# A change to a kernel

A Trainium2 kernel in raw Bass. Each change is traced through the code before it is run; then its result is given, and at the end why.

## The inputs

From the reference program:

~~~python
D_MODEL = 1024
BATCH = 1
SEQ = 128
DEPTH = 2
DEC_BATCH = 1
DEC_SEQ = 512
PAST_LEN = 128
GRID_W = 64
MIX_W = D_MODEL
HALF_W = MIX_W // 2
CONV_CH = HALF_W
CONV_K = 31
DIFF_HEADS = 4
DIFF_DH = HALF_W // (2 * DIFF_HEADS)
QK_W = DIFF_HEADS * 2 * DIFF_DH
AX_DIM = DIFF_DH // 2
ROPE_BASE = 10000.0
POOL_WINDOWS = (2, 4, 8, 16)
POOL_CH = HALF_W
POOL_GC = POOL_CH // len(POOL_WINDOWS)
SCONV_CH = HALF_W
SCONV_K = 3
N_GROUPS = 4
EXPERTS_PER_GROUP = 8
N_EXPERTS = N_GROUPS * EXPERTS_PER_GROUP
TOP_K = 2
EXPERT_HIDDEN = D_MODEL // 2
MOE_BLOCK = 128
Q_BLOCK = 128
N_EVEN = (DEPTH + 1) // 2
N_ODD = DEPTH // 2
N_ATTN_LAYERS = N_EVEN
EVEN_IN = 2 * CONV_CH + 3 * QK_W
ODD_IN = POOL_CH + 3 * SCONV_CH
EPS = 1e-6
kernel_name = 'hybrid_prefix_diffusion_step'
~~~

The reference program's inputs, by name, type and shape:

~~~text
x_prompt: float32 [1, 128, 1024]
x_sample: float32 [1, 512, 1024]
cache_k: float32 [1, 1, 128, 4, 2, 64]
cache_v: float32 [1, 1, 128, 4, 128]
c: float32 [1, 1024]
c_ctx: float32 [1024]
w_ada: float32 [2, 1024, 6144]
b_ada: float32 [2, 6144]
g_norm1: float32 [2, 1024]
g_norm2: float32 [2, 1024]
g_final: float32 [1024]
w_in_e: float32 [1, 1024, 2560]
conv_a_w: float32 [1, 31, 512]
conv_a_b: float32 [1, 512]
ln_a_g: float32 [1, 512]
ln_a_b: float32 [1, 512]
lam_q1: float32 [1, 64]
lam_k1: float32 [1, 64]
lam_q2: float32 [1, 64]
lam_k2: float32 [1, 64]
subln_g: float32 [1, 128]
w_out_e: float32 [1, 1024, 1024]
w_in_o: float32 [1, 1024, 2048]
pool_w: float32 [1, 4, 128, 128]
pool_scale: float32 [1, 512]
conv_d_w: float32 [1, 3, 512]
w_out_o: float32 [1, 1024, 1024]
w_router_g: float32 [2, 1024, 4]
b_router_g: float32 [2, 4]
w_router_e: float32 [2, 4, 1024, 8]
b_router_e: float32 [2, 4, 8]
w_gate: float32 [2, 32, 1024, 512]
w_up: float32 [2, 32, 1024, 512]
w_down: float32 [2, 32, 512, 1024]
~~~

## The kernel

This version passes the check below. Parts that the changes do not touch are left out, as marked.

~~~python
import math
from contextlib import ExitStack
import numpy as np
import concourse.bass as bass
from concourse import mybir
D, TOK, NT, DC = 1024, 640, 5, 8
NS, NP = 512, 128
HALF, HC = 512, 4
HEADS, DH, PAST = 4, 64, 128
TAPS, GRID_W, AX = 31, 64, 32
NG, EPG = 4, 8
NE = NG * EPG
CAP = 64
# ... lines 14 to 20 left out
SLOT = 4096
WINDOWS = (2, 4, 8, 16)
def shape_constants():
# ... lines 24 to 27 left out
    ang = np.concatenate([ar, ar, ac, ac], axis=1).T
    ang = np.concatenate([ang, ang], axis=0).astype(np.float32)
    rot = np.zeros((128, 128), np.float32)
# ... lines 31 to 35 left out
    strict = np.triu(np.ones((128, 128), np.float32), 1)
    pick = np.zeros((128, 4), np.float32)
# ... lines 38 to 44 stand in the diff
        cut = w / (np.minimum(p + w // 2 - 1, NP - 1) - np.maximum(p - w // 2, 0) + 1)
        edges[g, 0], edges[g, 1] = cut[:8], cut[-8:]
# ... lines 47 to 56 left out
def build(nc, a, out):
    f32, i32 = mybir.dt.float32, mybir.dt.int32
    ALU, ACT, AX_X = mybir.AluOpType, mybir.ActivationFunctionType, mybir.AxisListType.X
# ... lines 60 to 62 left out
    with ctx:
        def sb(name, cols, dt=f32):
            return ctx.enter_context(nc.sbuf_tensor(name, [128, cols], dt))
        X = sb("x_residual", NT * D)[:, :].rearrange("p (t d) -> p t d", t=NT)
        BC = sb("gates_by_token", 4 * D)[:, :].rearrange("p (q c d) -> p q c d", q=2, c=2)
# ... lines 68 to 75 stand in the diff
        iota = {}
        for n, w in (("g", NG), ("e", EPG), ("E", NE), ("c", 2 * CAP), ("b", NBLK), ("o", OVER), ("m", MORE)):
# ... lines 78 to 85 left out
        g_n1T = P1[:, 0:16].rearrange("p (l k) -> p l k", l=2)
        conv_bT, ln_gT, ln_bT, pool_sT = (P1[:, 16 + 4 * i:20 + 4 * i] for i in range(4))
# ... lines 88 to 91 left out
        MOD = sb("modulation_T", 2 * 32)[:, :].rearrange("p (l s c) -> p l c s", l=2, s=2)
        SC1 = sb("scale1_T", 32)[:, :].rearrange("p (l k s) -> p l k s", l=2, k=8)
# ... lines 94 to 103 left out
        oss, orstd = small[:, 20:40], small[:, 40:60]
# ... lines 105 to 116 left out
        def slot(s):
            return RING[:, s * SLOT:(s + 1) * SLOT]
        free45 = RING[:, 4 * SLOT:6 * SLOT]
        hT = scr(0, DC * TOK).rearrange("p (k t) -> p k t", k=DC)
# ... lines 121 to 127 stand in the diff
        qT = scr(5120, HC * TOK).rearrange("p (h t) -> p h t", h=HC)
        kT = scr(7680, HC * TOK).rearrange("p (h t) -> p h t", h=HC)
        V = scr(10240, NT * HALF).rearrange("p (t n) -> p t n", t=NT)
        KC = scr(12800, HALF)
        kcT = scr(13312, HALF).rearrange("p (h t) -> p h t", h=HC)
# ... lines 133 to 136 left out
        LAMV = scr(5120, 4 * DH)
        UP = free45[:, 0:HC * UPW].rearrange("p (j w) -> p j w", j=HC)
# ... lines 139 to 147 stand in the diff
        XPW = 8 * 3 + TOK
        TPW = 3 + TOK
        XP = scr(5120, XPW)
# ... lines 151 to 174 left out
        RT = 12800
# ... lines 176 to 178 left out
        A_, B_, C_, D_ = range(4)
# ... lines 180 to 186 left out
        def sig(name, *at):
            key = "_".join([name, *map(str, at)])
            if key not in sems:
                sems[key] = ctx.enter_context(nc.semaphore(key))
            return sems[key]
        slot_full = [sig("slot_full", s) for s in range(6)]
        psum_ready = [sig("psum_ready", p) for p in range(4)]
        psum_taken = [sig("psum_taken", p) for p in range(4)]
        def ada(l, c):
            return ("ada", l, c), a["w_ada"][l].rearrange("(k p) n -> p k n", p=128)[:, :, c * 512:(c + 1) * 512]
# ... lines 197 to 214 stand in the diff
        for n in range(2):
            last_product[("out_e", n)] = ("out", 0, NT - 1, n)
# ... lines 217 to 228 left out
        def page(eng, name):
            s, n = page_at[name]
            eng.wait_ge(slot_full[s], 16 * n)
            return slot(s).rearrange("p (k n) -> p k n", k=DC)
        uses, count = {}, [0] * 4
        def put(pair, *name):
            uses[name] = (pair, count[pair])
            count[pair] += 1
        def put_ab(names):
            for i, n in enumerate(names):
                put(i % 2, *n)
        UNITS = [(t, h) for t in range(4) for h in range(HEADS)] + [(4, h) for h in range(HEADS)]
# ... lines 241 to 251 stand in the diff
                if c > 4:
# ... lines 253 to 274 stand in the diff
        def put_tail(l):
            for t in range(NT):
# ... lines 277 to 303 left out
        def fill(eng, *name):
            p, n = uses[name]
            if n:
                eng.wait_ge(psum_taken[p], n)
            return PB[p]
        def filled(ins, *name):
            ins.then_inc(psum_ready[uses[name][0]], 1)
        def take(eng, *name):
            p, n = uses[name]
            eng.wait_ge(psum_ready[p], n + 1)
            return PB[p]
        def took(ins, *name):
            ins.then_inc(psum_taken[uses[name][0]], 1)
# ... lines 317 to 319 left out
        def after(eng, *name):
            p, n = uses[name]
            eng.wait_ge(psum_taken[p], n + 1)
        def chain(eng, name):
            s, n = sig(name), [0]
            def link(ins):
                ins.then_inc(s, 1)
                n[0] += 1
                eng.wait_ge(s, n[0])
            return link
        def cond_of(t):
            return 0 if t < 4 else 1
# ... lines 332 to 343 stand in the diff
            for l in range(2):
                for i, (_, name, src, s, before) in enumerate(p for p in plan if p[0] == l):
                    if l == 1 and i == 3:
                        sp.wait_ge(sig("experts_done", 0), 1)
                        for t in range(NT):
                            expert_rows(0, t)
                    if before == "expert":
# ... lines 351 to 366 stand in the diff
                    return w[bass.ds(e, 1)].rearrange("a (h p c) n -> p (a h) (c n)", h=2, p=128)
# ... lines 368 to 392 left out
                with nc.Fori(0, OVER // 2, engines=(SP,)) as it:
                    for par in range(2):
                        i = 2 * it + par
                        with sp.If(nb > i):
# ... lines 397 to 399 left out
                            sp.dma_start(gate_slot(3 * par + 1), gate_page(wu, e)).then_inc(sig("more_up", l, par), 16)
                            sp.wait_ge(sig("down_done", l), i + (NE - 1))
                            sp.dma_start(gate_slot(3 * par + 2), down_page(e)).then_inc(sig("more_down", l, par), 16)
                sp.wait_ge(sig("down_done", l), nb + NE)
            sp.wait_ge(sig("experts_done", 1), 1)
            for t in range(NT):
                expert_rows(1, t)
        @block.gpsimd
# ... lines 408 to 413 stand in the diff
                if c in (8, 9):
# ... lines 415 to 417 left out
                pool.dma_start(mod_dram[l, :, c * 512:(c + 1) * 512], MROW[c % 2]).then_inc(sig("rows_stored", c % 2), 16)
# ... lines 419 to 424 left out
            for j in range(HC):
# ... lines 426 to 428 left out
                pool.tensor_tensor(UP[:, j, 30 + NS:30 + TOK], GA[:, NS:], SG[:, NS:], ALU.mult).then_inc(sig("u_ready"), 1)
                if j:
# ... lines 431 to 441 stand in the diff
                    pool.memset(GW[:, 3072:4096], 0.0).then_inc(sig("starts_zero"), 1)
                    for at in (0, 8 + NS, 16 + TOK):
# ... lines 444 to 503 left out
                pool.sem_inc(sig("experts_done", l), 1)
                for t in range(NT):
                    pool.wait_ge(sig("y_gated"), NT * l + t + 1)
                    pool.tensor_tensor(X[:, t, :], X[:, t, :], YB[t][:, 0:D], ALU.add).then_inc(sig("combined", l), 1)
        @block.scalar
        def _(act):
            link = chain(act, "act_step")
# ... lines 511 to 517 stand in the diff
            for dst, parts in ((rows1, [a["g_norm1"].rearrange("l (c p) -> (l c) p", p=128),
# ... lines 519 to 522 left out
                at = 0
                for src in parts:
                    m = src.shape[0]
                    act.dma_start(dst[at:at + m, :], src).then_inc(sig("params_loaded"), 16)
                    at += m
                    n += 1
# ... lines 529 to 534 stand in the diff
                for l in range(2):
                    act.dma_start(WR[:, l, :, 0:NG], a["w_router_g"][l].rearrange("(p k) g -> p k g", k=DC)).then_inc(sig("tables_loaded"), 16)
                    for g in range(NG):
                        act.dma_start(WR[:, l, :, NG + g * EPG:NG + (g + 1) * EPG],
                                      a["w_router_e"][l, g].rearrange("(p k) e -> p k e", k=DC)).then_inc(sig("tables_loaded"), 16)
                    act.dma_start(BR[:, l, 0:NG], a["b_router_g"][l].partition_broadcast(128)).then_inc(sig("tables_loaded"), 16)
                    act.dma_start(BR[:, l, NG:36], a["b_router_e"][l].rearrange("g e -> (g e)").partition_broadcast(128)).then_inc(sig("tables_loaded"), 16)
                act.dma_start(KC, a["cache_k"].rearrange("b l t h c d -> (b l t) (h c d)")).then_inc(sig("cache_loaded"), 16)
                act.dma_start(VC, a["cache_v"].rearrange("b l t h c -> (b l t) (h c)")).then_inc(sig("cache_loaded"), 16)
            def norm_tile(t, junk):
                n = NORM[0]
                NORM[0] += 1
                act.activation(junk, X[:, t, :], ACT.Square, accum_out=ssq[:, t:t + 1]).then_inc(sig("squares_done"), 1)
                act.wait_ge(sig("mean_square"), n + 1)
                act.activation(rstd[:, t:t + 1], rstd[:, t:t + 1], ACT.Sqrt).then_inc(sig("root_done"), 1)
            NORM = [0]
# ... lines 551 to 566 stand in the diff
                for c in pages:
                    p = take(act, "adaT", l, c)
                    took(act.activation(MOD[:, l, 4 * c:4 * c + 4, :], p[:, 0:8].rearrange("p (m s) -> p m s", s=2), ACT.Copy), "adaT", l, c)
            def modulation_row(l, c, n):
                p = take(act, "row", l, c)
                if n // 2:
                    act.wait_ge(sig("rows_stored", c % 2), 16 * (n // 2))
# ... lines 574 to 665 left out
            for name, dst in (("q", qT), ("k", kT)):
                for j in range(HC):
                    p = take(act, name, j)
# ... lines 669 to 705 stand in the diff
                    take(act, "s", u, c)
# ... lines 707 to 709 left out
                    took(act.activation(PR[:, u % 2, c, 0:w], PB[uses[("s", u, c)][0]][:, 0:w], ACT.Exp, bias=snb[:, u % 2, c:c + 1],
                                        scale=DH ** -0.5, accum_out=sl[:, u % 2, c:c + 1]), "s", u, c)
            def turned(u):
                w = NS + PAST if UNITS[u][0] < 4 else NP
                p = take(act, "aT", u)
# ... lines 715 to 728 stand in the diff
            act.activation(orstd, orstd, ACT.Sqrt).then_inc(sig("o_root"), 1)
# ... lines 730 to 781 left out
        def _(dve):
            link = chain(dve, "vector_step")
            tt, ts, stt = dve.tensor_tensor, dve.tensor_scalar, dve.scalar_tensor_tensor
# ... lines 785 to 787 left out
            took(dve.tensor_copy(condT[:, :, 0:2], p[:, 0:16].rearrange("p (s k) -> p k s", s=2)), "cond")
# ... lines 789 to 805 stand in the diff
                NORM[0] += 1
                dve.wait_ge(sig("squares_done"), NORM[0])
                ts(rstd[:, t:t + 1], ssq[:, t:t + 1], 1.0 / D, EPS, ALU.mult, ALU.add).then_inc(sig("mean_square"), 1)
                dve.wait_ge(sig("root_done"), NORM[0])
                link(dve.reciprocal(rstd[:, t:t + 1], rstd[:, t:t + 1]))
            def normed(l):
                for t in range(NT):
                    inverse_root(t)
# ... lines 814 to 821 stand in the diff
            def tail(l):
                dve.wait_ge(sig("rows_back", 2), 32 * (l + 1))
                for t in range(NT):
                    for n in range(2):
                        p = take(dve, "out", l, t, n)
                        cols = slice(n * 512, (n + 1) * 512)
# ... lines 828 to 837 left out
            def routing(l):
                at = [RT + 25]
                dve.wait_ge(sig("tables_loaded"), 16 * 17)
                def tmp(*shape):
# ... lines 842 to 847 left out
                        v = v.rearrange("p (a b c) -> p a b c", a=shape[0], b=shape[1])
# ... lines 849 to 855 stand in the diff
                gl = LG[:, :, 0:NG]
# ... lines 857 to 979 left out
            for i in (1, 2, 3):
                after(dve, "par", i)
            ts(sub2, sublnT, 1.0 - LAM_INIT, None, ALU.mult).then_inc(sig("subln_ready"), 1)
# ... lines 983 to 991 stand in the diff
            link(tt(lv[:, :, 0, :], lv[:, :, 0, :], lv[:, :, 1, :], ALU.mult))
            dve.tensor_reduce(lam2, lv[:, :, 0, :], AX_X, ALU.add).then_inc(sig("lam_dots"), 1)
# ... lines 994 to 996 left out
            for j in range(HC):
                dve.wait_ge(sig("u_ready"), j + 1)
                ts(UO[:, j, :], UP[:, j, 0:UOW], conv_wT[:, 0, j:j + 1], conv_bT[:, j:j + 1], ALU.mult, ALU.add).then_inc(sig("conv_step", j), 1)
                for tap in range(1, TAPS):
                    dve.wait_ge(sig("conv_step", j), tap)
                    stt(UO[:, j, :], UP[:, j, tap:tap + UOW], conv_wT[:, tap, j:j + 1], UO[:, j, :], ALU.mult, ALU.add).then_inc(sig("conv_step", j), 1)
                    if (j, tap) in CONV_ADA:
                        rows_summed(0, CONV_ADA[(j, tap)])
# ... lines 1005 to 1010 stand in the diff
                p = take(dve, "rot", name, j)
                if n >= 2:
                    dve.wait_ge(sig("roped"), n - 1)
                took(tt(RQ[n % 2], p[:, 0:NS], sin, ALU.mult), "rot", name, j)
# ... lines 1015 to 1035 stand in the diff
                    p = take(dve, "s", u, c)
                    link(dve.tensor_reduce(smx[:, u % 2, c:c + 1], p[:, 0:w], AX_X, ALU.max))
# ... lines 1038 to 1051 left out
            NU = len(UNITS)
            for i in range(NU + 2):
                if 1 <= i <= NU:
# ... lines 1055 to 1074 stand in the diff
            normed(1)
            modulated(1)
# ... lines 1077 to 1080 left out
            for j in range(HC):
                after(dve, "xc", j)
                odd_rows("xc", j)
                src, n = XP, XPW
                for s in range(j + 1):
# ... lines 1086 to 1088 left out
                    src = dst
# ... lines 1090 to 1125 left out
        def _(pe):
            mm = pe.matmul
# ... lines 1128 to 1132 left out
            def ada_products(l, c):
                w = page(pe, ("ada", l, c))
                p = fill(pe, "ada", l, c)
                for k in range(DC):
                    rows = slice(32 * (k % 4), 32 * (k % 4) + 32)
                    ins = mm(p[rows, 0:512], condT[:, k, :], w[:, k, :], start=(k < 4), stop=(k >= 4))
                filled(ins, "ada", l, c)
            def turned_sums(l, c):
                rows = ROWS_OF[ADA_NO[(l, c)] % 2]
                p = fill(pe, "adaT", l, c)
                after(pe, "ada", l, c)
                for m in range(4):
                    ins = mm(p[:, 2 * m:2 * m + 2], rows[:, m * 128:(m + 1) * 128], PICK, start=True, stop=True)
                filled(ins, "adaT", l, c)
            def row_sums(l, c):
                p = fill(pe, "row", l, c)
                after(pe, "ada", l, c)
                filled(mm(p[0:2, 0:512], PICK, ROWS_OF[ADA_NO[(l, c)] % 2], start=True, stop=True), "row", l, c)
            def first_norm(l, chunks=range(DC)):
                pe.wait_ge(sig("normed", l), NT)
                for k in chunks:
                    p = fill(pe, "hT", l, k)
                    for t in range(NT):
# ... lines 1156 to 1162 stand in the diff
                for cols in (slice(0, NS), slice(NS, TOK)):
                    for k in range(DC):
                        ins = mm(p[:, cols], w[:, k, j * 128:(j + 1) * 128], hT[:, k, cols], start=(k == 0), stop=(k == DC - 1))
                filled(ins, *name)
                return ins
# ... lines 1168 to 1285 left out
            after(pe, "cond")
# ... lines 1287 to 1299 stand in the diff
            for j in range(HC):
                for name, w, c in (("ga", wa, 4 + 2 * j), ("gb", wb, 5 + 2 * j)):
                    project(w, j, name, j)
# ... lines 1303 to 1336 stand in the diff
                        ins = mm(p[:, 0:HALF], hT[:, k, name[1] * 128:(name[1] + 1) * 128], w[:, k, :], start=(k == 0), stop=(k == DC - 1))
                    filled(ins, *name)
                else:
# ... lines 1340 to 1350 stand in the diff
            filled(ins, "kout")
# ... lines 1352 to 1379 left out
            pe.wait_ge(sig("roped"), 8)
            after(pe, "kcT")
            after(pe, "v", NT - 1)
            NU = len(UNITS)
            for i in range(NU + 2):
                if i < NU:
# ... lines 1386 to 1399 stand in the diff
                filled(ins, "oT", h)
            pe.wait_ge(sig("cat_u"), HC)
# ... lines 1402 to 1462 left out
~~~

## The check

Each version is built for the chip and then run in the instruction-level simulator with its race detector on. The run must end, and the outputs must be finite and agree with the reference within bounds. A version can fail by a data race, a semaphore race, a deadlock, NaN or inf, wrong values, a read of memory that it has not written, or a refusal by the build. The simulator fills memory that was never written with NaN and refuses most reads of bytes that still belong to an earlier tile.

## Change 1, to the kernel above

~~~diff
--- before.py
+++ after.py
@@ -38,7 +38,7 @@
     for i in range(4):
         pick[32 * i, 0] = pick[32 * i + 1, 1] = 1
     square = np.concatenate([np.eye(128, dtype=np.float32), np.ones((128, 128), np.float32), strict, rot,
-                             np.cos(ang), np.sin(ang), pick], axis=1)
+                             pick, np.cos(ang), np.sin(ang)], axis=1)
     edges = np.zeros((HC, 2, 8), np.float32)
     for g, w in enumerate(WINDOWS):
         p = np.arange(NP)
@@ -68,8 +68,8 @@
         RING = sb("weight_ring", 6 * SLOT)
         SQ = sb("square_consts", 4 * 128 + 2 * NS + 4)
         ident, ones, strict, rot = (SQ[:, i * 128:(i + 1) * 128] for i in range(4))
-        cos, sin = SQ[:, 512:512 + NS], SQ[:, 512 + NS:512 + 2 * NS]
-        PICK = SQ[:, 512 + 2 * NS:514 + 2 * NS]
+        PICK = SQ[:, 512:514]
+        cos, sin = SQ[:, 516:516 + NS], SQ[:, 516 + NS:516 + 2 * NS]
         NIO = NG + EPG + NE + 2 * CAP + NBLK + OVER + MORE
         IO = sb("iotas", NIO)
         o = 0
@@ -121,7 +121,7 @@
         XN = free45[:, 0:NT * D].rearrange("p (t d) -> p t d", t=NT)
         GW = BC.rearrange("p q c d -> p (q c d)")
         ROWS_OF = [GW[:, 2048 + 512 * i:2560 + 512 * i] for i in range(2)]
-        BIAS = [GW[:, 3072 + 512 * i:3584 + 512 * i] for i in range(2)]
+        BIAS = [GW[:, at:at + 512] for at in (3072, 3584, 0, 512)]
         UPW, UOW = 15 * 3 + TOK, 15 + TOK
         MROW = [GW[0:2, 512 * i:512 * i + 512] for i in range(2)]
         GROW = [GW[0:2, 1024 + 512 * i:1536 + 512 * i] for i in range(2)]
@@ -139,9 +139,9 @@
         UO = free45[:, HC * UPW:HC * (UPW + UOW)].rearrange("p (j w) -> p j w", j=HC)
         assert HC * (UPW + UOW) + HC * TOK <= 2 * SLOT
         catU = free45[:, HC * (UPW + UOW):HC * (UPW + UOW) + HC * TOK].rearrange("p (j t) -> p j t", j=HC)
-        QC, RQ = [catU[:, i, 0:NS] for i in range(2)], [catU[:, 2 + i, 0:NS] for i in range(2)]
+        QC, RQ = [GW[:, NS * i:NS * (i + 1)] for i in range(2)], [GW[:, 1024 + NS * i:1024 + NS * (i + 1)] for i in range(2)]
         MU, RS = scr(14336, UOW), scr(14336 + UOW, UOW)
-        SQB = [free45[:, i * UOW:(i + 1) * UOW] for i in range(2)]
+        SQB = [free45[:, i * UOW:(i + 1) * UOW] for i in range(HC)]
         PR = scr(0, 4 * TOK).rearrange("p (u c t) -> p u c t", u=2, c=2)
         OR = scr(2560, NT * HALF).rearrange("p (t n) -> p t n", t=NT)
         oT = scr(5120, HC * TOK).rearrange("p (h t) -> p h t", h=HC)
@@ -197,18 +197,19 @@
         def mix(tag, c):
             w = {"in_e": a["w_in_e"], "out_e": a["w_out_e"], "in_o": a["w_in_o"], "out_o": a["w_out_o"]}[tag][0]
             return (tag, c), w.rearrange("(k p) n -> p k n", p=128)[:, :, c * 512:(c + 1) * 512]
-        dense = [[(0, ada(0, 0)), (1, ada(0, 1)), (2, ada(0, 2)), (3, ada(0, 3)),
+        dense = [[(0, ada(0, 0)), (1, ada(0, 2)), (2, ada(0, 1)), (3, ada(0, 3)),
                   (0, mix("in_e", 0)), (1, mix("in_e", 1)), (2, ada(0, 4)), (3, ada(0, 5)), (2, ada(0, 6)), (3, ada(0, 7)),
                   (2, ada(0, 8)), (3, ada(0, 9)), (2, ada(0, 10)), (3, ada(0, 11)), (2, mix("in_e", 2)), (3, mix("in_e", 3)),
-                  (0, mix("in_e", 4)), (1, ada(1, 0)), (2, mix("out_e", 0)), (3, mix("out_e", 1)),
-                  (1, ada(1, 1)), (1, ada(1, 2)), (1, ada(1, 3))],
+                  (0, mix("in_e", 4)), (1, ada(1, 0)), (1, ada(1, 1)), (1, ada(1, 2)), (1, ada(1, 3)),
+                  (2, mix("out_e", 0)), (3, mix("out_e", 1))],
                  [(0, mix("in_o", 0)), (1, mix("in_o", 1)), (2, mix("in_o", 3)), (3, ada(1, 4)), (3, ada(1, 5)),
                   (3, ada(1, 6)), (3, ada(1, 7)), (0, mix("in_o", 2)), (3, ada(1, 8)), (3, ada(1, 9)), (3, ada(1, 10)),
                   (3, ada(1, 11)), (3, mix("out_o", 0)), (1, mix("out_o", 1))]]
-        ADA_ORDER = [(l, c) for l in range(2) for c in range(12)]
+        ADA_ORDER = [(0, c) for c in (0, 2, 1, 3, 4, 5, 6, 7, 8, 9, 10, 11)] + [(1, c) for c in range(12)]
         ADA_NO = {name: n for n, name in enumerate(ADA_ORDER)}
         ODD_STEPS = [("xc", j) for j in range(HC)] + [("hd", 0), ("cg", 0), ("hd", 1), ("cg", 1), ("hd", 2)]
-        ATTENTION_ADA = {2: 0, 6: 1, 10: 2, 14: 3}
+        def bias_at(n):
+            return (n, 1) if n < 4 else (n % 2, (n - 4) // 2 + 2)
         last_product = {("in_e", 0): ("ga", 3), ("in_e", 1): ("gb", 3), ("in_e", 2): ("q", 3), ("in_e", 3): ("k", 3),
                         ("in_e", 4): ("v", 4), ("in_o", 0): ("xc", 3), ("in_o", 1): ("hd", 3), ("in_o", 3): ("cg", 3),
                         ("in_o", 2): ("bg", 3)}
@@ -241,11 +242,13 @@
         put(D_, "cond")
         put(C_, "ada", 0, 0)
         put(A_, "par", 1), put(B_, "par", 2), put(A_, "par", 3)
-        put(C_, "ada", 0, 1), put(D_, "adaT", 0, 0)
         put_ab([("hT", 0, k) for k in range(2)])
-        put(C_, "ada", 0, 2), put(D_, "adaT", 0, 1)
-        put(C_, "ada", 0, 3), put(D_, "adaT", 0, 2), put(D_, "adaT", 0, 3)
-        put_ab([("hT", 0, k) for k in range(2, DC)])
+        put(C_, "ada", 0, 2), put(D_, "adaT", 0, 0)
+        put(C_, "ada", 0, 1), put(D_, "adaT", 0, 2)
+        put(C_, "ada", 0, 3), put(D_, "adaT", 0, 1), put(D_, "adaT", 0, 3)
+        put(C_, "hT", 0, 2), put(D_, "hT", 0, 3)
+        for k in range(4, DC):
+            put(k % 4, "hT", 0, k)
         for j in range(HC):
             for name, pair, c in (("ga", A_, 4 + 2 * j), ("gb", B_, 5 + 2 * j)):
                 put(pair, name, j), put(C_, "ada", 0, c)
@@ -253,22 +256,24 @@
                     put(D_, "row", 0, c - 1)
         put(D_, "row", 0, 11)
         put_ab([("q", j) for j in range(HC)])
-        put_ab([("k", j) for j in range(HC)])
-        VALUES_ORDER = [("mean",), ("v", 0), ("rot", "q", 0), ("rot", "q", 1), ("v", 1), ("rot", "q", 2), ("rot", "q", 3), ("var",),
+        put(C_, "kcT")
+        for j in range(HC):
+            put((A_, B_)[j % 2], "k", j), put(C_, "ada", 1, j)
+            if j == 1:
+                put(C_, "mean")
+            if j:
+                put(D_, "adaT", 1, j - 1)
+        VALUES_ORDER = [("v", 0), ("adaT", 1, 3), ("rot", "q", 0), ("rot", "q", 1), ("var",), ("v", 1), ("rot", "q", 2), ("rot", "q", 3),
                         ("v", 2), ("rot", "k", 0), ("rot", "k", 1), ("v", 3), ("rot", "k", 2), ("rot", "k", 3), ("v", 4)]
         for name in VALUES_ORDER:
-            put({"v": (A_, B_), "rot": (C_, D_), "mean": (C_,), "var": (D_,)}[name[0]][name[-1] % 2 if len(name) > 1 else 0], *name)
-        put(C_, "kcT"), put(D_, "kout")
+            put({"v": (A_, B_), "rot": (C_, D_), "adaT": (D_, D_), "var": (D_, D_)}[name[0]][name[-1] % 2 if len(name) > 1 else 0], *name)
+        put(D_, "kout")
         NU = len(UNITS)
         for i in range(NU + 2):
             if i < NU:
                 put(A_, "s", i, 0), put(B_, "s", i, 1)
             if 1 <= i <= NU:
                 put(C_, "aT", i - 1)
-            if i in ATTENTION_ADA:
-                put(D_, "ada", 1, ATTENTION_ADA[i])
-            if i - 1 in ATTENTION_ADA:
-                put(C_, "adaT", 1, ATTENTION_ADA[i - 1])
             if i >= 2:
                 put(D_, "av", i - 2)
         put_ab([("oT", h) for h in range(HEADS)])
@@ -332,12 +337,15 @@
         block = ctx.enter_context(nc.Block())
         @block.sync
         def _(sp):
-            sp.wait_ge(sig("cond_loaded"), 32)
             def bias_row(l, c):
                 n = ADA_NO[(l, c)]
-                if n >= 2:
-                    sp.wait_ge(sig("rows_summed"), n - 1)
-                sp.dma_start(BIAS[n % 2][0:2, :], a["b_ada"][l, c * 512:(c + 1) * 512].partition_broadcast(2)).then_inc(sig("bias_row", n % 2), 16)
+                buf, nth = bias_at(n)
+                if nth > 1:
+                    sp.wait_ge(sig("rows_summed"), n - 3 if nth == 2 else n - 1)
+                sp.dma_start(BIAS[buf][0:2, :], a["b_ada"][l, c * 512:(c + 1) * 512].partition_broadcast(2)).then_inc(sig("bias_row", buf), 16)
+            for t in range(4):
+                sp.dma_start(X[:, t, :], a["x_sample"][0, 128 * t:128 * (t + 1), :]).then_inc(sig("x_loaded", t), 16)
+            sp.dma_start(X[:, 4, :], a["x_prompt"][0]).then_inc(sig("x_loaded", 4), 16)
             rows = y_dram.rearrange("(t p four) d -> t p (four d)", p=128, four=4)
             def expert_rows(l, t):
                 sp.dma_start(YB[t], rows[t]).then_inc(sig("y_back", t), 16)
@@ -351,16 +359,13 @@
                         sp.wait_ge(sig("down_done" if s == 2 else "gate_up_done", 0), NE if s == 3 else NE - 1)
                     elif before is not None:
                         page_free(sp, before)
+                    sp.dma_start(slot(s).rearrange("p (k n) -> p k n", k=DC), src).then_inc(slot_full[s], 16)
                     if name[0] == "ada":
                         if name[1:] == (0, 0):
                             sp.wait_ge(sig("starts_zero"), 1)
                         if name[1:] == (1, 4):
                             sp.wait_ge(sig("starts_zero"), 2)
                         bias_row(*name[1:])
-                    sp.dma_start(slot(s).rearrange("p (k n) -> p k n", k=DC), src).then_inc(slot_full[s], 16)
-                    if name == ("ada", 0, 0):
-                        sp.dma_start(X[:, 0:4, :], a["x_sample"][0].rearrange("(t p) d -> p t d", p=128)).then_inc(sig("x_loaded"), 16)
-                        sp.dma_start(X[:, 4, :], a["x_prompt"][0]).then_inc(sig("x_loaded"), 16)
                 wg, wu = a["w_gate"][l], a["w_up"][l]
                 wd = a["w_down"][l]
                 def gate_page(w, e):
@@ -408,6 +413,7 @@
         def _(pool):
             link = chain(pool, "pool_step")
             pool.memset(condT, 0.0).then_inc(sig("cond_zero"), 1)
+            pool.memset(GW[:, 0:1024], 0.0)
             pool.memset(GW[:, 3072:4096], 0.0).then_inc(sig("starts_zero"), 1)
             def rows_out(l, c):
                 after(pool, "row", l, c)
@@ -431,11 +437,28 @@
                     rows_out(0, 3 + 2 * j)
                 rows_out(0, 4 + 2 * j)
             rows_out(0, 11)
-            for n, (name, j) in enumerate([("q", j) for j in range(HC)] + [("k", j) for j in range(HC)]):
+            def cosines(n):
+                name, j = ("q", "k")[n // HC], n % HC
                 after(pool, name, j)
                 if n >= 2:
                     pool.wait_ge(sig("roped"), n - 1)
                 pool.tensor_tensor(QC[n % 2], {"q": qT, "k": kT}[name][:, j, 0:NS], cos, ALU.mult).then_inc(sig("cos_part"), 1)
+            pool.wait_ge(sig("angles_loaded"), 16)
+            for i in range(2):
+                pool.wait_ge(sig("rows_stored", i), 16 * 4)
+            cosines(0)
+            cosines(1)
+            for j in range(1, HC):
+                pool.wait_ge(sig("conv_step", j - 1), TAPS)
+                pool.wait_ge(sig("conv_step", j), TAPS)
+                link(pool.tensor_tensor(RS, UO[:, j], RS if j > 1 else UO[:, 0], ALU.add))
+            pool.sem_inc(sig("conv_summed"), 1)
+            for j in range(1, HC):
+                pool.wait_ge(sig("conv_squares"), j + 1)
+                link(pool.tensor_tensor(SQB[0], SQB[0], SQB[j], ALU.add))
+            pool.sem_inc(sig("squares_summed"), 1)
+            for n in range(2, 2 * HC):
+                cosines(n)
             for l in range(2):
                 if l == 1:
                     pool.wait_ge(sig("combined", 0), NT)
@@ -511,7 +534,7 @@
             rows4, rows1, rows2, rows3 = (scr(14336 + 128 * i, 128) for i in range(4))
             act.dma_start(rows4[0:8, :], a["c"][0].rearrange("(k p) -> k p", p=128)).then_inc(sig("cond_loaded"), 16)
             act.dma_start(rows4[8:16, :], a["c_ctx"].rearrange("(k p) -> k p", p=128)).then_inc(sig("cond_loaded"), 16)
-            act.dma_start(SQ[:, :], a["const_square"]).then_inc(sig("consts_loaded"), 16)
+            act.dma_start(SQ[:, 0:516], a["const_square"][:, 0:516]).then_inc(sig("consts_loaded"), 16)
             act.wait_ge(sig("cond_loaded"), 32)
             act.activation(rows4[0:16, :], rows4[0:16, :], ACT.Silu).then_inc(sig("cond_ready"), 1)
             n = 0
@@ -529,6 +552,7 @@
             for i, nm in enumerate(("lam_q1", "lam_k1", "lam_q2", "lam_k2")):
                 act.dma_start(LAMV[:, i * DH:(i + 1) * DH], a[nm][0].partition_broadcast(128)).then_inc(sig("lam_loaded"), 16)
             def tables_and_caches():
+                act.dma_start(SQ[:, 516:], a["const_square"][:, 516:]).then_inc(sig("angles_loaded"), 16)
                 act.dma_start(IO[:, :], a["const_iotas"].partition_broadcast(128)).then_inc(sig("tables_loaded"), 16)
                 act.dma_start(ROWN[:, :], a["const_rows"]).then_inc(sig("tables_loaded"), 16)
                 act.dma_start(EDG.rearrange("p j e w -> p (j e w)"), a["const_edges"].partition_broadcast(128)).then_inc(sig("tables_loaded"), 16)
@@ -551,16 +575,18 @@
             def first_norm(l):
                 for t in range(NT):
                     if l == 0:
-                        act.wait_ge(sig("x_loaded"), 32)
+                        act.wait_ge(sig("x_loaded", t), 16)
                     else:
                         act.wait_ge(sig("combined", 0), t + 1)
                     norm_tile(t, XN[:, t, :])
                 if l == 0:
-                    shift_and_scale(0, range(4))
+                    shift_and_scale(0, (0, 2))
                 for k in range(0, DC, 2):
+                    if l == 0 and k == 4:
+                        shift_and_scale(0, (1, 3))
                     p = take(act, "hT", l, k)
-                    if k == 0:
-                        act.wait_ge(sig("modulated", l), 1)
+                    if k % 4 == 0:
+                        act.wait_ge(sig("modulated", l), k // 4 + 1)
                     act.activation(hT[:, k, 0:NS], p[:, 0:NS], ACT.Identity, bias=MOD[:, l, k, 0:1], scale=SC1[:, l, k, 0:1])
                     took(act.activation(hT[:, k, NS:], p[:, NS:TOK], ACT.Identity, bias=MOD[:, l, k, 1:2], scale=SC1[:, l, k, 1:2]), "hT", l, k)
             def shift_and_scale(l, pages):
@@ -669,37 +695,39 @@
                     took(act.activation(dst[:, j, :], p[:, 0:TOK], ACT.Copy), name, j)
                     if (name, j) == ("q", 0):
                         modulation_row(0, 11, 7)
+                    if (name, j) == ("q", 3):
+                        p = take(act, "kcT")
+                        took(act.activation(kcT.rearrange("p h t -> p (h t)"), p[:, 0:HALF], ACT.Copy), "kcT")
+                    if name == "k" and j:
+                        shift_and_scale(1, [j - 1])
+                    if (name, j) == ("k", 2):
+                        p = take(act, "mean")
+                        took(act.activation(MU[:, 0:TOK], p[:, 0:TOK], ACT.Copy, scale=1.0 / HALF), "mean")
+                    if (name, j) == ("k", 3):
+                        for i in range(HC):
+                            act.wait_ge(sig("centred"), i + 1)
+                            act.activation(SQB[i], UO[:, i, :], ACT.Square).then_inc(sig("conv_squares"), 1)
             for name in VALUES_ORDER:
-                if name[0] == "mean":
-                    p = take(act, "mean")
-                    took(act.activation(MU[:, 0:TOK], p[:, 0:TOK], ACT.Copy, scale=1.0 / HALF), "mean")
                 if name[0] == "v":
                     p = take(act, *name)
                     took(act.activation(V[:, name[1], :], p[:, 0:HALF], ACT.Copy), *name)
-                if name == ("v", 0):
-                    for j in range(HC):
-                        act.wait_ge(sig("centred"), j + 1)
-                        if j >= 2:
-                            act.wait_ge(sig("squares_summed"), j - 1)
-                        act.activation(SQB[j % 2], UO[:, j, :], ACT.Square).then_inc(sig("conv_squares"), 1)
+                if name[0] == "adaT":
+                    shift_and_scale(1, [name[2]])
                 if name[0] == "var":
                     p = take(act, "var")
                     act.wait_ge(sig("eps_ready"), 1)
                     took(act.activation(RS[:, 0:TOK], p[:, 0:TOK], ACT.Sqrt, bias=eps1, scale=1.0 / HALF), "var")
-            p = take(act, "kcT")
-            took(act.activation(kcT.rearrange("p h t -> p (h t)"), p[:, 0:HALF], ACT.Copy), "kcT")
+                if name == ("v", 2):
+                    for j in range(HC):
+                        act.wait_ge(sig("conv_normed"), j + 1)
+                        act.activation(catU[:, j, 0:NS], UO[:, j, 0:NS], ACT.Silu, bias=ln_bT[:, j:j + 1], scale=ln_gT[:, j:j + 1])
+                        act.activation(catU[:, j, NS:], UO[:, j, 15 + NS:], ACT.Silu, bias=ln_bT[:, j:j + 1], scale=ln_gT[:, j:j + 1]).then_inc(sig("cat_u"), 1)
             p = take(act, "kout")
             took(act.activation(KC, p[:, 0:HALF], ACT.Copy), "kout")
             after(act, "kout")
             act.dma_start(out["new_cache_k"].rearrange("b l t h c d -> (b l t) (h c d)"), KC).then_inc(sig("outputs_stored"), 16)
             after(act, "v", 4)
             act.dma_start(out["new_cache_v"].rearrange("b l t h c -> (b l t) (h c)"), V[:, 4, :]).then_inc(sig("outputs_stored"), 16)
-            for j in range(HC):
-                act.wait_ge(sig("conv_normed"), j + 1)
-                if j == 0:
-                    act.wait_ge(sig("roped"), 8)
-                act.activation(catU[:, j, 0:NS], UO[:, j, 0:NS], ACT.Silu, bias=ln_bT[:, j:j + 1], scale=ln_gT[:, j:j + 1])
-                act.activation(catU[:, j, NS:], UO[:, j, 15 + NS:], ACT.Silu, bias=ln_bT[:, j:j + 1], scale=ln_gT[:, j:j + 1]).then_inc(sig("cat_u"), 1)
             def exps(u):
                 w = NS + PAST if UNITS[u][0] < 4 else NP
                 for c in range(2):
@@ -715,14 +743,18 @@
                 if u >= 2:
                     take(act, "av", u - 2)
                 took(act.activation(AT[:, u % 2, 0:w], p[:, 0:w], ACT.Copy), "aT", u)
+            def head_squares(u):
+                t, h = UNITS[u]
+                after(act, "av", u)
+                act.activation(SQB[1][:, 0:128], OR[:, t, h * 128:(h + 1) * 128], ACT.Square, accum_out=oss[:, 4 * t + h:4 * t + h + 1]).then_inc(sig("head_squares"), 1)
             NU = len(UNITS)
-            for i in range(NU + 1):
+            for i in range(NU + 2):
                 if i < NU:
                     exps(i)
-                if i >= 1:
+                if 1 <= i <= NU:
                     turned(i - 1)
-                if i - 1 in ATTENTION_ADA:
-                    shift_and_scale(1, [ATTENTION_ADA[i - 1]])
+                if i >= 2:
+                    head_squares(i - 2)
                 if i == 14:
                     modulation_back(0, [(2, BC[:, 0])])
             act.wait_ge(sig("o_mean_square"), 1)
@@ -789,17 +821,19 @@
             def rows_summed(l, c):
                 n = ADA_NO[(l, c)]
                 p = take(dve, "ada", l, c)
-                dve.wait_ge(sig("bias_row", n % 2), 16 * (n // 2 + 1))
+                buf, nth = bias_at(n)
+                dve.wait_ge(sig("bias_row", buf), 16 * nth)
                 if n >= 2:
                     ll, cc = ADA_ORDER[n - 2]
                     take(dve, "adaT" if cc < 4 else "row", ll, cc)
-                took(tt(ROWS_OF[n % 2], p[:, 0:512], BIAS[n % 2], ALU.add), "ada", l, c)
+                took(tt(ROWS_OF[n % 2], p[:, 0:512], BIAS[buf], ALU.add), "ada", l, c)
                 after(dve, "ada", l, c)
                 dve.sem_inc(sig("rows_summed"), 1)
-            def scale1(l):
-                for c in range(4):
+            def scale1(l, part):
+                for c in (part, 2 + part):
                     after(dve, "adaT", l, c)
-                stt(SC1[:, l], MOD[:, l, 8:16, :], 1.0, g_n1T[:, l, :].unsqueeze(2).broadcast_to([128, DC, 2]),
+                k = slice(4 * part, 4 * part + 4)
+                stt(SC1[:, l, k], MOD[:, l, 8 + 4 * part:12 + 4 * part, :], 1.0, g_n1T[:, l, k].unsqueeze(2).broadcast_to([128, 4, 2]),
                     ALU.add, ALU.mult).then_inc(sig("modulated", l), 1)
             NORM = [0]
             def inverse_root(t):
@@ -814,8 +848,11 @@
                     ts(XN[:, t, :], X[:, t, :], rstd[:, t:t + 1], None, ALU.mult).then_inc(sig("normed", l), 1)
             def modulated(l):
                 for k in range(1, DC, 2):
-                    if k == 1:
-                        dve.wait_ge(sig("modulated", l), 1)
+                    if l == 0 and k == 5:
+                        rows_summed(0, 3)
+                        scale1(0, 1)
+                    if k % 4 == 1:
+                        dve.wait_ge(sig("modulated", l), k // 4 + 1)
                     p = take(dve, "hT", l, k)
                     ts(hT[:, k, 0:NS], p[:, 0:NS], SC1[:, l, k, 0:1], MOD[:, l, k, 0:1], ALU.mult, ALU.add)
                     took(ts(hT[:, k, NS:], p[:, NS:TOK], SC1[:, l, k, 1:2], MOD[:, l, k, 1:2], ALU.mult, ALU.add), "hT", l, k)
@@ -849,7 +886,8 @@
                     return v
                 LG = tmp(NT, 36)
                 if l == 0:
-                    scale1(1)
+                    scale1(1, 0)
+                    scale1(1, 1)
                 p = take(dve, "logit", l)
                 took(tt(LG, p[:, 512:512 + 36 * NT].rearrange("p (t n) -> p t n", t=NT), BR[:, l, :].unsqueeze(1).broadcast_to([128, NT, 36]), ALU.add), "logit", l)
                 after(dve, "logit", l)
@@ -983,9 +1021,9 @@
             link(dve.tensor_copy(strict_bf[:, :], strict))
             dve.memset(ones_bf[:, :], 1.0).then_inc(sig("bf_ready"), 1)
             normed(0)
-            for c in range(1, 4):
-                rows_summed(0, c)
-            scale1(0)
+            rows_summed(0, 2)
+            rows_summed(0, 1)
+            scale1(0, 0)
             modulated(0)
             dve.wait_ge(sig("lam_loaded"), 64)
             lv = LAMV.rearrange("p (i two d) -> p i two d", i=2, two=2)
@@ -1005,6 +1043,15 @@
             dve.wait_ge(sig("lam_exps"), 1)
             link(tt(lam_neg, laml[:, 1:2], laml[:, 0:1], ALU.subtract))
             link(ts(lam_neg, lam_neg, -LAM_INIT, None, ALU.add))
+            rows_summed(1, 0)
+            rows_summed(1, 1)
+            after(dve, "mean")
+            for j in range(HC):
+                dve.wait_ge(sig("conv_summed"), 1)
+                tt(UO[:, j, 0:NS], UO[:, j, 0:NS], MU[:, 0:NS], ALU.subtract)
+                tt(UO[:, j, 15 + NS:], UO[:, j, 15 + NS:], MU[:, NS:TOK], ALU.subtract).then_inc(sig("centred"), 1)
+            rows_summed(1, 2)
+            rows_summed(1, 3)
             def roped(name, j):
                 n = 4 * (name == "k") + j
                 dst = {"q": qT, "k": kT}[name]
@@ -1015,21 +1062,17 @@
                 after(dve, "rot", name, j)
                 dve.wait_ge(sig("cos_part"), n + 1)
                 tt(dst[:, j, 0:NS], QC[n % 2], RQ[n % 2], ALU.add).then_inc(sig("roped"), 1)
-            after(dve, "mean")
-            for j in range(HC):
-                dve.wait_ge(sig("conv_step", j), TAPS)
-                tt(UO[:, j, 0:NS], UO[:, j, 0:NS], MU[:, 0:NS], ALU.subtract)
-                tt(UO[:, j, 15 + NS:], UO[:, j, 15 + NS:], MU[:, NS:TOK], ALU.subtract).then_inc(sig("centred"), 1)
-            for j in range(HC):
-                roped("q", j)
+            roped("q", 0)
+            roped("q", 1)
             after(dve, "var")
             link(dve.reciprocal(RS[:, 0:TOK], RS[:, 0:TOK]))
-            dve.wait_ge(sig("centred"), HC)
             dve.wait_ge(sig("conv_squares"), HC)
             for j in range(HC):
+                dve.wait_ge(sig("centred"), j + 1)
                 tt(UO[:, j, 0:NS], UO[:, j, 0:NS], RS[:, 0:NS], ALU.mult)
                 tt(UO[:, j, 15 + NS:], UO[:, j, 15 + NS:], RS[:, NS:TOK], ALU.mult).then_inc(sig("conv_normed"), 1)
-                roped("k", j)
+            for name, j in [("q", 2), ("q", 3)] + [("k", j) for j in range(HC)]:
+                roped(name, j)
             def maxima(u):
                 w = NS + PAST if UNITS[u][0] < 4 else NP
                 for c in range(2):
@@ -1055,20 +1098,17 @@
                     mixed(i - 1)
                 if i < NU:
                     maxima(i)
-                if i in ATTENTION_ADA:
-                    rows_summed(1, ATTENTION_ADA[i])
                 if i >= 2:
                     heads_out(i - 2)
             after(dve, "av", NU - 1)
-            sq = PR.rearrange("p u c t -> p (u c t)")
-            flat = OR.rearrange("p t n -> p (t n)")
-            link(tt(sq, flat, flat, ALU.mult))
-            link(dve.tensor_reduce(oss, sq.rearrange("p (u e) -> p u e", e=128), AX_X, ALU.add))
+            dve.wait_ge(sig("head_squares"), NU)
             ts(orstd, oss, 1.0 / 128, EPS, ALU.mult, ALU.add).then_inc(sig("o_mean_square"), 1)
             dve.wait_ge(sig("o_root"), 1)
             link(dve.reciprocal(orstd, orstd))
-            o3 = flat.rearrange("p (u e) -> p u e", e=128)
-            tt(o3, o3, orstd.unsqueeze(2).broadcast_to([128, 20, 128]), ALU.mult).then_inc(sig("o_normed"), 1)
+            scale4 = orstd.rearrange("p (t h) -> p t h", h=HEADS)
+            for h in range(HEADS):
+                o3 = OR[:, :, h * 128:(h + 1) * 128]
+                tt(o3, o3, scale4[:, :, h:h + 1].broadcast_to([128, NT, 128]), ALU.mult).then_inc(sig("o_normed"), 1)
             tail(0)
             routing(0)
             experts(0)
@@ -1156,7 +1196,7 @@
                         ins = pe.transpose(p[:, t * 128:(t + 1) * 128], XN[:, t, k * 128:(k + 1) * 128], ident)
                     filled(ins, "hT", l, k)
                 if chunks[-1] == DC - 1:
-                    for k in (DC - 2, DC - 1):
+                    for k in range(DC - 4, DC):
                         after(pe, "hT", l, k)
             def project(w, j, *name):
                 p = fill(pe, *name)
@@ -1287,13 +1327,13 @@
             pe.wait_ge(sig("cond_zero"), 1)
             ada_products(0, 0)
             feature_parameters()
-            ada_products(0, 1)
-            turned_sums(0, 0)
             first_norm(0, range(2))
             ada_products(0, 2)
+            turned_sums(0, 0)
+            ada_products(0, 1)
+            turned_sums(0, 2)
+            ada_products(0, 3)
             turned_sums(0, 1)
-            ada_products(0, 3)
-            turned_sums(0, 2)
             turned_sums(0, 3)
             first_norm(0, range(2, DC))
             wa, wb = page(pe, ("in_e", 0)), page(pe, ("in_e", 1))
@@ -1303,34 +1343,36 @@
                     ada_products(0, c)
                     if c > 4:
                         row_sums(0, c - 1)
-            for c, name in ((2, "q"), (3, "k")):
-                w = page(pe, ("in_e", c))
-                for j in range(HC):
-                    project(w, j, name, j)
-                    if (name, j) == ("q", 0):
-                        row_sums(0, 11)
+            w = page(pe, ("in_e", 2))
+            for j in range(HC):
+                project(w, j, "q", j)
+                if j == 0:
+                    row_sums(0, 11)
+            pe.wait_ge(sig("cache_loaded"), 32)
+            p = fill(pe, "kcT")
+            for h in range(HEADS):
+                ins = pe.transpose(p[:, h * 128:(h + 1) * 128], KC[:, h * 128:(h + 1) * 128], ident)
+            filled(ins, "kcT")
+            def sum_of_channels(name, src):
+                p = fill(pe, name)
+                mm(p[:, 0:NS], ones, src[:, 0:NS], start=True, stop=True)
+                filled(mm(p[:, NS:TOK], ones, src[:, 15 + NS:15 + TOK], start=True, stop=True), name)
+            w = page(pe, ("in_e", 3))
+            for j in range(HC):
+                project(w, j, "k", j)
+                ada_products(1, j)
+                if j == 1:
+                    pe.wait_ge(sig("conv_summed"), 1)
+                    sum_of_channels("mean", RS)
+                if j:
+                    turned_sums(1, j - 1)
             w = page(pe, ("in_e", 4))
-            def mean_of_conv():
-                p = fill(pe, "mean")
-                for cols, src in ((slice(0, NS), slice(0, NS)), (slice(NS, TOK), slice(15 + NS, 15 + TOK))):
-                    for j in range(HC):
-                        pe.wait_ge(sig("conv_step", j), TAPS)
-                        ins = mm(p[:, cols], ones, UO[:, j, src], start=(j == 0), stop=(j == HC - 1))
-                filled(ins, "mean")
-            def variance_of_conv():
-                p = fill(pe, "var")
-                for j in range(HC):
-                    pe.wait_ge(sig("conv_squares"), j + 1)
-                    mm(p[:, 0:NS], ones, SQB[j % 2][:, 0:NS], start=(j == 0), stop=(j == HC - 1))
-                    ins = mm(p[:, NS:TOK], ones, SQB[j % 2][:, 15 + NS:15 + TOK], start=(j == 0), stop=(j == HC - 1))
-                    if j < HC - 1:
-                        ins.then_inc(sig("squares_summed"), 1)
-                filled(ins, "var")
             for name in VALUES_ORDER:
-                if name[0] == "mean":
-                    mean_of_conv()
+                if name[0] == "adaT":
+                    turned_sums(1, name[2])
                 elif name[0] == "var":
-                    variance_of_conv()
+                    pe.wait_ge(sig("squares_summed"), 1)
+                    sum_of_channels("var", SQB[0])
                 elif name[0] == "v":
                     p = fill(pe, *name)
                     for k in range(DC):
@@ -1340,11 +1382,6 @@
                     after(pe, *name[1:])
                     p = fill(pe, *name)
                     filled(mm(p[:, 0:NS], rot, {"q": qT, "k": kT}[name[1]][:, name[2], 0:NS], start=True, stop=True), *name)
-            pe.wait_ge(sig("cache_loaded"), 32)
-            p = fill(pe, "kcT")
-            for h in range(HEADS):
-                ins = pe.transpose(p[:, h * 128:(h + 1) * 128], KC[:, h * 128:(h + 1) * 128], ident)
-            filled(ins, "kcT")
             p = fill(pe, "kout")
             for h in range(HEADS):
                 ins = pe.transpose(p[:, h * 128:(h + 1) * 128], kT[:, h, NS:], ident)
@@ -1386,14 +1423,10 @@
                     scores(i)
                 if 1 <= i <= NU:
                     turn(i - 1)
-                if i in ATTENTION_ADA:
-                    ada_products(1, ATTENTION_ADA[i])
-                if i - 1 in ATTENTION_ADA:
-                    turned_sums(1, ATTENTION_ADA[i - 1])
                 if i >= 2:
                     values(i - 2)
-            pe.wait_ge(sig("o_normed"), 1)
             for h in range(HEADS):
+                pe.wait_ge(sig("o_normed"), h + 1)
                 p = fill(pe, "oT", h)
                 for t in range(NT):
                     ins = pe.transpose(p[:, t * 128:(t + 1) * 128], OR[:, t, h * 128:(h + 1) * 128], ident)
~~~

### Trace

1. The hunks, in the diff's order.
- Constants: `pick` moves ahead of cos/sin. `PICK` = SQ 512:514, cos = 516:1028, sin = 1028:1540.
- `BIAS` grows to four buffers, GW 3072, 3584, 0 and 512. `QC`/`RQ` move from catU to GW 0:2048. `SQB` gets HC buffers.
- Pages: ada(0,2) before ada(0,1), and ada(1,0..3) ahead of out_e. `ADA_ORDER` and `bias_at` follow.
- PSUM `put` order: hT 0,1 on A,B; ada/adaT on C/D; hT 2 on C, hT 3 on D, then k % 4. kcT, mean, ada(1,*) and adaT(1,*) move before attention.
- sync: X loads per tile; the bias DMA follows its page.
- gpsimd: a second memset, `cosines`, and channel sums into RS and SQB[0].
- scalar: split const load, `first_norm` split into pages (0,2) and (1,3), kcT, mean, squares and catU moved, `head_squares` added.
- vector: `rows_summed`, `scale1(l, part)`, `modulated` with an inner `rows_summed(0, 3)`, centring, rope and head norm.
- tensor: start sequence, ada(1,*) interleaved, sums of channels, per-head `o_normed`.

2. Constants. 128*4 = 512, then 4 pick columns, then 2*512 of angles, total 1540, which equals `4 * 128 + 2 * NS + 4`. The first DMA moves 0:516 under `consts_loaded`. The rest raises `angles_loaded`, and gpsimd waits on it before `cosines(0)`. The DVE reads sin in `roped` only after centring, whose `conv_summed` wait follows that gpsimd wait. This closes.

3. Bias buffers. n = 0..3 use buffers 0..3 with nth 1. n = 4 gives buffer 0, nth 2, and waits `rows_summed` >= 1. n = 5 gives buffer 1, nth 2, and waits 2. n = 6 gives buffer 0, nth 3, and waits 5, so n = 4 has been read. Buffers 2 and 3 are zeroed by `pool.memset(GW[:, 0:1024], 0.0)`, and sync waits for `starts_zero`, raised by the next memset. Each Q7 core takes its own share in order, and the second memset completes only when all eight have finished, so its increment covers the first. MROW overlaps buffers 2 and 3, but its first writer is row (0,4), whose n = 4 sum follows n = 3 on the DVE. This closes too.

4. Start sequence on the PE, in program order: ada(0,0) [C], par 1..3, `first_norm(0, range(2))` giving hT 0 [A] and hT 1 [B], ada(0,2) [C], adaT(0,0) [D], ada(0,1) [C], adaT(0,2) [D], ada(0,3) [C], adaT(0,1) [D], adaT(0,3) [D], then `first_norm(0, range(2, DC))`, giving hT 2 [C], hT 3 [D], hT 4 [A] and so on. The puts list C: ada(0,0), (0,2), (0,1), (0,3), hT 2; and D: cond, adaT(0,0), (0,2), (0,1), (0,3), hT 3. The two orders agree, so the pair counts are consistent.

5. Does the consumer side supply those fills? D has cond as use 0, adaT(0,0) 1, adaT(0,2) 2, adaT(0,1) 3, adaT(0,3) 4, hT 3 5 (if the left-out lines put nothing before cond; the offset would not matter). `fill` for adaT(0,3) waits until adaT(0,1) is taken. The only taker that raises `psum_taken` for adaT is `took` inside `shift_and_scale` on scalar.

6. Scalar in `first_norm(0)`, by hand. After five norms it runs `shift_and_scale(0, (0, 2))`, taking adaT(0,0) and adaT(0,2). At k = 0 it takes hT 0, which the PE has filled, and waits `modulated` >= 1. At k = 2 it executes `p = take(act, "hT", l, k)`, a wait on `psum_ready[C]` for hT 2. Only at k = 4 does `shift_and_scale(0, (1, 3))` take adaT(0,1).
The PE fills hT 2 after `turned_sums(0, 3)`, and that call's `fill` waits for adaT(0,1) to be taken. So scalar at k = 2 waits for the PE, and the PE in `turned_sums(0, 3)` waits for scalar at k = 4. That is a cycle.

7. Could another engine break it? The vector side runs `rows_summed(0, 2)`, `rows_summed(0, 1)`, `scale1(0, 0)`, `modulated(0)`. `scale1(0, 0)` waits for adaT 0 and 2 to be taken, which scalar has done, so `modulated` reaches 1. In `modulated(0)`, k = 1 takes hT 1 and passes. k = 3 executes `take(dve, "hT", l, k)` for hT 3. `rows_summed(0, 3)` stands behind `if l == 0 and k == 5`, one trip later.
`turned_sums(0, 3)` also has `after(pe, "ada", l, c)`, which needs the `took` of ada(0,3) from that `rows_summed`. hT 3 comes after it on the PE. This is a second, independent cycle through the vector engine.

8. Is `rows_summed(0, 3)` or a take of adaT(0,1) anywhere earlier? The old loop `for c in range(1, 4)` is removed, and its replacement names only c = 2 and c = 1. Left-out vector lines before it can hold only unchanged calls; the old loop already covered c = 3, so none should be there. On scalar the old call `range(4)` became `(0, 2)`. The increments do not exist early under any printed line.

9. Could the PE reorder past the wait? The Trainium skill's TensorE page lets only LDWEIGHTS be pulled ahead, while matmuls stay in program order. The transposes for hT 2 are matmuls behind a blocked semaphore wait on that queue, so they are never issued.

10. Remaining places, briefly.
- SQB: 4*655 = 2620 columns lie within UP's 4*685 = 2740. The squares wait for `centred`, which follows `conv_summed`, so UP is dead by then.
- QC over MROW: gpsimd waits `rows_stored` >= 64 on both parities, and eight rows at four each give 64.
- catU no longer shares bytes with RQ, so dropping the `roped` wait leaves no overlap.
- RS: gpsimd writes it before "var" rewrites it, and "var" follows `squares_summed`; the PE's read for the mean is followed by scalar's take of that mean.
- `head_squares` writes SQB[1] in slot 4 during attention. The waits on the first expert loads into slots 4 and 5 are left out, so nothing is concluded.
- `o_normed` rises once per head, and the PE waits h + 1 before head h.

11. Weighing. Both cycles arise in the first normalisation of layer 0, before any projection, and hold on every schedule because they rest on program order and semaphore counts alone. No race or bad value was found before that point. The forecast is a run that stops, with PE held in `turned_sums(0, 3)`, scalar waiting for hT 2 and vector waiting for hT 3.

Verdict before the run: it deadlocks (chance of passing: 2 in 100).

### Result

The version deadlocked.

~~~text
DeadlockException: Deadlock detected!
simulate(): machine quiescent with 11 timeline(s) still parked — deadlock:
  Core 0: PE waits for ACT, ACT waits for PE.
  The program has branches, so an instruction said to be still to come may never run.
  Core 0: PE is stuck at I-3979 (EventSemaphore, just before kernel.py:1185): psum_taken_3 (Sem113) is 3 and must be >= 4. ACT I-1282 (Activation, kernel.py:595) would add 1, but comes 2 instructions after I-1279, where ACT is stuck; 63 more instructions would add to it.
  Core 0: ACT is stuck at I-1279 (Activation, kernel.py:590): psum_ready_2 (Sem108) is 4 and must be >= 5. PE I-3990 (Matmult, kernel.py:1196) would add 1, but comes 10 instructions after I-3979, where PE is stuck; 63 more instructions would add to it.
  Core 0: PL is stuck at I-451 (EventSemaphore, just before kernel.py:429): psum_taken_2 (Sem112) is 3 and must be >= 6. ACT I-1280 (Activation, kernel.py:591) would add 1, but comes 1 instruction after I-1279, where ACT is stuck; 64 more ins
~~~

## Why change 1 failed

Another version passed the same check. Against the failing version:

~~~diff
--- before.py
+++ after.py
@@ -582,7 +582,7 @@
                 if l == 0:
                     shift_and_scale(0, (0, 2))
                 for k in range(0, DC, 2):
-                    if l == 0 and k == 4:
+                    if l == 0 and k == 2:
                         shift_and_scale(0, (1, 3))
                     p = take(act, "hT", l, k)
                     if k % 4 == 0:
@@ -698,11 +698,11 @@
                     if (name, j) == ("q", 3):
                         p = take(act, "kcT")
                         took(act.activation(kcT.rearrange("p h t -> p (h t)"), p[:, 0:HALF], ACT.Copy), "kcT")
+                    if (name, j) == ("k", 1):
+                        p = take(act, "mean")
+                        took(act.activation(MU[:, 0:TOK], p[:, 0:TOK], ACT.Copy, scale=1.0 / HALF), "mean")
                     if name == "k" and j:
                         shift_and_scale(1, [j - 1])
-                    if (name, j) == ("k", 2):
-                        p = take(act, "mean")
-                        took(act.activation(MU[:, 0:TOK], p[:, 0:TOK], ACT.Copy, scale=1.0 / HALF), "mean")
                     if (name, j) == ("k", 3):
                         for i in range(HC):
                             act.wait_ge(sig("centred"), i + 1)
@@ -746,7 +746,7 @@
             def head_squares(u):
                 t, h = UNITS[u]
                 after(act, "av", u)
-                act.activation(SQB[1][:, 0:128], OR[:, t, h * 128:(h + 1) * 128], ACT.Square, accum_out=oss[:, 4 * t + h:4 * t + h + 1]).then_inc(sig("head_squares"), 1)
+                act.activation(UP.rearrange("p j w -> p (j w)")[:, 128 * u:128 * (u + 1)], OR[:, t, h * 128:(h + 1) * 128], ACT.Square, accum_out=oss[:, 4 * t + h:4 * t + h + 1]).then_inc(sig("head_squares"), 1)
             NU = len(UNITS)
             for i in range(NU + 2):
                 if i < NU:
@@ -848,8 +848,9 @@
                     ts(XN[:, t, :], X[:, t, :], rstd[:, t:t + 1], None, ALU.mult).then_inc(sig("normed", l), 1)
             def modulated(l):
                 for k in range(1, DC, 2):
+                    if l == 0 and k == 3:
+                        rows_summed(0, 3)
                     if l == 0 and k == 5:
-                        rows_summed(0, 3)
                         scale1(0, 1)
                     if k % 4 == 1:
                         dve.wait_ge(sig("modulated", l), k // 4 + 1)
~~~

On pair D the uses are cond 0, adaT(0,0) 1, adaT(0,2) 2, adaT(0,1) 3 and adaT(0,3) 4. PE in `turned_sums(0, 3)` therefore needs `psum_taken_3` >= 4, and it is 3 because adaT(0,1) is not taken. ACT takes it in `shift_and_scale(0, (1, 3))`, placed at k == 4. At k == 2 ACT already waits for hT 2, use 4 of pair C, so `psum_ready_2` must reach 5 and stands at 4. PE would fill hT 2 only after `turned_sums(0, 3)`.

A second cycle goes through the vector engine. hT 3 is awaited at k == 3 while `rows_summed(0, 3)` stands at k == 5, and `turned_sums(0, 3)` needs that sum first. The printed message does not name it.

The repair moves the ACT call to k == 2 and `rows_summed(0, 3)` to k == 3. Both now precede the takes that blocked, so the cycles are cured, not silenced.

The repair also removes a later cycle, not run here: ACT took "mean" after `shift_and_scale(1, [1])`, but PE's `ada_products(1, 2)` needs pair C, which "mean" still held.

The deciding rule comes from the code: each fill waits for the previous use of its pair to be taken, and each engine meets its waits in program order. A chip would hang on the same semaphores.

The trace in hindsight. The cause was right. Steps 5 and 6 decided it, and the message's 3 against 4 and 4 against 5 match their use numbers. Step 7's vector cycle is real by the code; the passing version does not have it.

Step 1 is false in "kcT, mean, ada(1,*) and adaT(1,*) move before attention": kcT and mean already stood before attention; only ada(1,*) and adaT(1,*) moved there.

Step 10 overlooked the later "mean" cycle on pair C. Step 8 leaned on left-out vector lines, but the removed loop over c = 1 to 3 supports it. Step 10's doubt about `head_squares` and the expert loads is not settled by this result, since the run stopped earlier. Step 10 also did not remark that all twenty `head_squares` writes go to the same 128 columns. The passing version gives each its own 128 columns of UP, still in slot 4; neither run shows whether that edit was needed.

To carry over. When PSUM uses are reordered or moved to another pair, replay each pair's use list against the program order of every consumer. Check that each engine takes use n before it waits for anything the producer issues after the fill that needs n released.
